# A change to a kernel

A Trainium2 kernel in raw Bass for eight cores. Each change is traced through the code before it is run; then its result is given, and at the end why.

## The inputs

From the reference program:

~~~python
D_MODEL = 1024
BATCH = 1
SEQ = 2048
DEPTH = 1
CONV_WIDTH = D_MODEL
CONV_K = 3
MLA_HEADS = 8
QK_NOPE = 128
QK_ROPE = 64
V_HEAD = 128
Q_LORA = 384
KV_LORA = 256
MLA_WIDTH = MLA_HEADS * V_HEAD
ROPE_THETA = 10000.0
Q_BLOCK = 128
EPS = 1e-6
_SEGMENTS = [CONV_WIDTH, CONV_WIDTH, CONV_WIDTH, CONV_WIDTH,
             Q_LORA, KV_LORA, QK_ROPE, MLA_WIDTH,
             D_MODEL, D_MODEL]
N_IN = int(sum(_SEGMENTS))
SPLIT_POINTS = [int(v) for v in np.cumsum(_SEGMENTS)[:-1]]
kernel_name = "hybrid_conv_mla_gated_merge"
_drawn_inputs = setup_inputs
def setup_inputs(seed: int = 0) -> dict:
    key = jax.random.key(seed)
    ks = jax.random.split(key, 20)
    f32 = jnp.float32
    def w(k, shape, fan_in):
        return jax.random.normal(k, shape, f32) * (fan_in ** -0.5)
    def gain(k, shape):
        return 1.0 + 0.01 * jax.random.normal(k, shape, f32)
    x = jax.random.normal(ks[0], (BATCH, SEQ, D_MODEL), f32)
    c = jax.random.normal(ks[1], (BATCH, D_MODEL), f32)
    positions = jnp.broadcast_to(jnp.arange(SEQ, dtype=jnp.int32)[None, :], (BATCH, SEQ))
    return {
        "x": x,
        "c": c,
        "positions": positions,
        "w_ada": w(ks[2], (DEPTH, D_MODEL, 3 * D_MODEL), D_MODEL) * 0.1,
        "b_ada": 0.01 * jax.random.normal(ks[3], (DEPTH, 3 * D_MODEL), f32),
        "g_pre": gain(ks[4], (DEPTH, D_MODEL)),
        "w_in": w(ks[5], (DEPTH, D_MODEL, N_IN), D_MODEL),
        "conv_w": w(ks[6], (DEPTH, CONV_K, CONV_WIDTH), CONV_K),
        "w_conv_out": w(ks[7], (DEPTH, CONV_WIDTH, D_MODEL), CONV_WIDTH),
        "g_q": gain(ks[8], (DEPTH, Q_LORA)),
        "w_uq": w(ks[9], (DEPTH, Q_LORA, MLA_HEADS * (QK_NOPE + QK_ROPE)), Q_LORA),
        "g_kv": gain(ks[10], (DEPTH, KV_LORA)),
        "w_ukv": w(ks[11], (DEPTH, KV_LORA, MLA_HEADS * (QK_NOPE + V_HEAD)), KV_LORA),
        "w_mla_out": w(ks[12], (DEPTH, MLA_WIDTH, D_MODEL), MLA_WIDTH),
        "w_out": w(ks[13], (DEPTH, D_MODEL, D_MODEL), D_MODEL),
        "g_post": gain(ks[14], (DEPTH, D_MODEL)),
    }
def setup_inputs(seed=0):
    import zlib
    import numpy as np
    out = dict(_drawn_inputs(seed))
    spreads = {}
    factors = {'b_ada': 5.474,
     'g_pre': 8.0,
     'g_q': 22.993,
     'w_uq': 6.15,
     'g_kv': 24.445,
     'w_ukv': 3.416,
     'w_mla_out': 3.444,
     'g_post': 64.0}
    for name, (base, spread) in spreads.items():
        noise = np.random.default_rng([zlib.crc32(name.encode()), seed]).standard_normal(out[name].shape)
        drawn = base * np.exp(spread * noise) if base else spread * noise
        out[name] = __import__('jax').numpy.asarray(drawn.astype(out[name].dtype))
    for name, factor in factors.items():
        out[name] = (out[name] * factor).astype(out[name].dtype)
    return out
~~~

## The kernel

This version passes the check below. Parts that the changes do not touch are left out, as marked.

~~~python
from contextlib import ExitStack
import numpy as np
import concourse.bass as bass
from concourse import mybir
CORES = 8
P = 128
SEQ, D = 2048, 1024
KD = D // P
SB = SEQ // P
RUN = P // CORES
OWN = SB * RUN
TB = OWN // P
CONV_K = 3
PAD = CONV_K - 1
HALO = SB * PAD
EXT = OWN + HALO
EXT_AT = [*range(0, EXT - P, P), EXT - P]
HEADS, NOPE, ROPE, VD = 8, 128, 64, 128
HALF = ROPE // 2
Q_LORA, KV_LORA = 384, 256
KQ, KL = Q_LORA // P, KV_LORA // P
KVW = KV_LORA + ROPE
EPS = 1e-6
ROPE_THETA = 10000.0
SCALE = float((NOPE + ROPE) ** -0.5)
MASKED = -3.0e38
CH = 512
# ... lines 28 to 31 left out
ACT = mybir.ActivationFunctionType
ALU = mybir.AluOpType
AX = mybir.AxisListType
C_BADA = 0
C_GPRE = C_BADA + 3 * KD
C_GQ = C_GPRE + KD
C_CONV = C_GQ + KQ
C_GPOST = C_CONV + CONV_K * KD
C_ROW = C_GPOST + KD
N_CST = C_ROW + 1
ROUND = 12582912.0
def _parts(x, bits, n):
    out = []
    for _ in range(n - 1):
        e = np.floor(np.log2(x))
        step = 2.0 ** (e - bits + 1)
        p = np.floor(x / step) * step
        out.append(float(p))
        x = x - p
    return out + [float(np.float32(x))]
TWO_PI = _parts(2.0 * np.pi, 8, 5)
TURN_STEPS = 2 + len(TWO_PI)
TAB_STEPS = 2 + 2 * (2 + len(TWO_PI)) + 1
TABLE = SB + TB
RAW = 4
RING, RING_F = 3, 5
AHEAD = 2
UNITS = []
TILES = []
FIRST = 5
START = FIRST + RING
ADA_RAW = 7
R_BANK, R_AT = FIRST - 1, 128
GKV_IN, HMASK_IN, INVF_IN = (D, KV_LORA), (D + KV_LORA, HALO), (D + KV_LORA + HALO, HALF)
ROWS = D + KV_LORA + HALO + HALF
START_LOADS = [({"x": "xt", "s": "scale", "t": "shift", "k": "kw", "o": "xo"}[w[0]], int(w[1:])) for w in
               ("s0 k0 x0 x1 s1 s2 x2 s3 x3 s4 k1 s5 x4 s6 x5 s7 x6 t0 t1 x7 t2 o0 o1 x8 t3 t4 x9 t5 t6 x10 t7 x11").split()]
def start_products():
    at = START_LOADS.index
    when = {(n, k): max(at(("xt", n)), at(("scale", k)) + 1, at(("kw", 2 * k // KD))) for n in range(FIRST) for k in range(KD)}
    return sorted(when, key=lambda p: (when[p], p[0], p[1]))
START_PRODUCTS = start_products()
START_FIRST, START_LAST = {}, {}
# ... lines 75 to 77 left out
EXTRA = {}
W_TILES = []
def _unit(kind, i, tile=None):
    if tile is not None and tile not in W_TILES:
        W_TILES.append(tile)
        TILES.append(tile)
    UNITS.append((kind, i, W_TILES.index(tile) if tile is not None else None))
def _behind(*work):
    EXTRA.setdefault(len(UNITS) - 1, []).append(work)
# ... lines 87 to 128 left out
    for pair in range(HEADS // 2):
# ... lines 130 to 138 left out
        if pair in (0, 2):
# ... lines 140 to 167 left out
M_A_BEHIND, GATE_B_BEHIND = ("w1", KQ + 7 * KD + 1), ("w1", KQ + 6 * KD + 5)
POS_BEHIND = ("xt", SB - 3)
TAB_UNITS = range(SB - 5, SB)
W_FINAL = len(W_TILES)
# ... lines 172 to 174 left out
UNIT_AT = {(kind, i): n for n, (kind, i, _) in enumerate(UNITS)}
TILE_AT = {t: s for s, t in enumerate(TILES)}
W_AT = {t: j for j, t in enumerate(W_TILES)}
LAST_USE = {}
for _n, (_, _, _j) in enumerate(UNITS):
    if _j is not None:
        LAST_USE[_j] = _n
N_UNITS = len(UNITS)
DEEP = 2 * RAW
DEEP_TO = TILE_AT[("w1", KQ + 5 * KD + 2)]
RAW_PLACE, RAW_TURN, RAW_BEFORE = {}, {}, {}
_held, _turn = {}, [0] * DEEP
for _s in range(FIRST, len(TILES)):
    _p = (_s - FIRST) % (DEEP if _s < DEEP_TO else RAW)
    RAW_PLACE[_s], RAW_TURN[_s], RAW_BEFORE[_s] = _p, _turn[_p], _held.get(_p)
    _held[_p] = _s
    _turn[_p] += 1
DEEP_LAST = max(W_AT[TILES[_s]] for _s in range(FIRST, DEEP_TO) if RAW_PLACE[_s] >= RAW and TILES[_s] in W_AT)
ROTARY = {}
for _kind, _i, _ in UNITS:
    if _kind == "qr":
        ROTARY[_i] = len(ROTARY)
def tile_width(t):
    kind = t[0]
    if kind in ("uq", "qr"):
        return 2 * Q_LORA
    return 1024
def latent_columns(i):
    n = ROPE if i == KL else P
    return slice(i * P, i * P + n), slice(i * D, i * D + KD * n), n
OL_PAIRS = [[], [0], [1], [2, 3]]
OL_EARLY = SB - 2
F_EARLY = 2
A_UNITS = [[0, 1, 2, 3], [4, 5], [6, 7]] + [[b] for b in range(8, SB)]
EXP_AHEAD = 2
CHUNKS, GROUPS = [], []
for _blocks in A_UNITS:
    _ch, _keys, _off = [], [], 0
# ... lines 213 to 220 left out
CHUNK_N, BANK_USE = {}, {}
_uses = [0] * 4
for _ch in CHUNKS:
    for _b, _c, _bank, _, _ in _ch:
        CHUNK_N[_b, _c] = len(CHUNK_N)
        BANK_USE[_b, _c] = (_bank, _uses[_bank])
        _uses[_bank] += 1
SCORE_USES = list(_uses)
SEGMENTS = {}
BLOCK_END = {}
for _u, _g in enumerate(GROUPS):
    for _i, _keys in enumerate(_g):
        for _b, _, _ in _keys:
# ... lines 234 to 236 left out
GROUP_N = {}
# ... lines 238 to 240 left out
GROUP_END = [max(s for (u, i, _), s in SEGMENTS.items() if GROUP_N[u, i] == n) for n in range(len(GROUP_N))]
def attention_steps():
    steps = [("scores", -1, i) for i in range(len(CHUNKS[0]))]
    late = []
# ... lines 245 to 247 left out
        late = []
# ... lines 249 to 262 left out
STEPS = attention_steps()
TURNS = {s[0:1] + s[1:]: n for n, s in enumerate(x for x in STEPS if x[0] in ("turn", "out"))}
P_LAST = {}
for _s, _n in TURNS.items():
    if _s[0] == "turn":
        P_LAST[_s[1]] = max(P_LAST.get(_s[1], 0), _n)
def build(nc, xo, xtok, pos, cst, crow, gkv, invf, hmask, wada, xall, xt, w1, kvw, uq, qr, uk, uv, mo, wo, out):
    with ExitStack() as ctx:
        sem = lambda name: ctx.enter_context(nc.semaphore(name))
        sems = lambda name, n: [sem(f"{name}{i}") for i in range(n)]
        psum = ctx.enter_context(nc.psum_tensor("psum", [P, 8, CH], F32))
        base = (nc.sbuf_base + 63) // 64 * 64
        def at(name, kib, shape, dt=F32):
            return nc.alloc_sbuf_tensor_at(name, [P] + list(shape), dt, offset=base + int(kib * 1024))
# ... lines 277 to 295 left out
        k_gain = at("k_gain", 2.59375, [KL])
# ... lines 297 to 300 left out
        top = at("top", 7.8125, [SB])
        neg_max = at("neg_max", 7.875, [SB])
        total = at("total", 7.9375, [SB])
        inverse = at("inverse", 8, [SB])
        R = 13.5625
        raw_a = at("raw", R, [RAW, 1024])
        R += 16
        w_hi = at("w_hi", R, [RING, 1024], F32R)
        w_lo = at("w_lo", R + 12, [RING, 1024], F32R)
        q_lat = at("q_lat", R + 24, [KQ, OWN])
        junk_l = at("junk_l", R + 27, [KV_LORA])
        rt_k = at("rt_k", R + 24, [4, 4, HALF])
        probs = at("probs", R, [2, SEQ])
# ... lines 314 to 323 left out
        zgate = at("zgate", R, [KD, OWN])
        ada_raw = [at(f"ada_raw{n}", R + kib, [D]) for n, kib in enumerate((-4, 0, 4, 56, 60, 64, 70 + 74))]
        R += 8
        raw_b = at("raw_b", R, [RAW, 1024])
        qd_hi = at("qd_hi", R, [HEADS, OWN], F32R)
        qd_lo = at("qd_lo", R + 8, [HEADS, OWN], F32R)
        o_lat = at("o_lat", R, [KL, HEADS, SB, RUN])
        R += 16
        x_raw = [at(f"x_raw{n}", R + 4 * n, [1024]) for n in range(4)]
        h_hi = at("h_hi", R, [KD, EXT], F32R)
        h_lo = at("h_lo", R + 9, [KD, EXT], F32R)
        kw_lo = at("kw_lo", R + 18, [KD, KVW], F32R)
        v_t = at("v_t", R + 18, [2, EXT])
# ... lines 337 to 379 left out
        kT_hi = at("kT_hi", R, [KL, SEQ], F32R)
        kT_lo = at("kT_lo", R + 16, [KL, SEQ], F32R)
        kn_hi = at("kn_hi", R + 32, [SB, KV_LORA], F32R)
        kn_lo = at("kn_lo", R + 48, [SB, KV_LORA], F32R)
        kr_hi = at("kr_hi", R + 64, [SEQ], F32R)
        kr_lo = at("kr_lo", R + 72, [SEQ], F32R)
        ol_hi = at("ol_hi", R, [KL, HEADS, OWN], F32R)
        ol_lo = at("ol_lo", R + 16, [KL, HEADS, OWN], F32R)
        o_g = at("o_g", R + 32, [HEADS, OWN])
        o_hi = at("o_hi", R + 40, [HEADS, OWN], F32R)
        o_lo = at("o_lo", R + 48, [HEADS, OWN], F32R)
        m_hi = at("m_hi", R + 56, [KD, OWN], F32R)
        m_lo = at("m_lo", R + 64, [KD, OWN], F32R)
        m_a2 = at("m_a2", R + 72, [KD, OWN])
        e_t = at("e_t", R + 32, [HEADS, OWN])
        sq_o = at("sq_o", R, [2, CH])
        m_a_d = nc.dram_tensor("m_a_d", (P, KD, OWN), F32)
        gate_b_d = nc.dram_tensor("gate_b_d", (P, KD, OWN), F32)
        cst_in = sem("cst_in")
        crow_in = sem("crow_in")
        row_in = sem("row_in")
        kw_scaled = sem("kw_scaled")
        lat_a = sem("lat_a")
        rope_a = sem("rope_a")
        xo_in = sems("xo_in", 2)
        x_in = sems("x_in", FIRST)
        pos_in = sem("pos_in")
        raw_in = sems("raw_in", DEEP)
        ada_in = sems("ada_in", ADA_RAW)
        ma_out = sem("ma_out")
        gb_out = sem("gb_out")
        ma_in = sem("ma_in")
        gb_in = sem("gb_in")
        xtok_in = sem("xtok_in")
# ... lines 414 to 464 left out
        s_full = sem("s_full")
# ... lines 466 to 469 left out
        t_free = sems("t_free", 2)
        pt_hi_r = sem("pt_hi_r")
        pv_done = sem("pv_done")
        iv_step = sem("iv_step")
        acc_free = sem("acc_free")
        ol_hi_r = sem("ol_hi_r")
        ol_lo_r = sem("ol_lo_r")
        f_full = sem("f_full")
        f_free = sems("f_free", 8)
        og_hi_r = sem("og_hi_r")
        og_lo_r = sem("og_lo_r")
        m_ready = sem("m_ready")
        m_hi_r = sem("m_hi_r")
# ... lines 483 to 490 left out
        def bank(n):
            return psum[:, n % 8, :]
        def wait_free(eng, n):
            eng.wait_ge(p_free[n % 8], n // 8 + 1)
        def free(ins, n):
            ins.then_inc(p_free[n % 8], 1)
        def unit(*key):
            return UNIT_AT[key]
        def w_split(j):
            if j < W_FINAL:
                slot = (j - FIRST) % RING
                return w_hi[:, slot, :], w_lo[:, slot, :]
            f = j - W_FINAL
            return f_hi[:, f % RING_F, :], f_lo[:, f % RING_F, :]
        def w_buffer_free(eng, j):
            f = j - W_FINAL - RING_F
            if j < START:
                return
            if j < W_FINAL:
                eng.wait_ge(p_full, LAST_USE[j - RING] + 1)
            elif f < 0:
                eng.wait_ge(s_full, len(CHUNK_N))
            elif f < 2:
                eng.wait_ge(f_full, (f + 1) * HEADS // 2)
            elif f < 2 + KD:
                eng.wait_ge(f_full, HEADS + f - 1)
            else:
                eng.wait_ge(wo_used, f - 2 - KD + 1)
        def raw_tile(s):
            place = RAW_PLACE[s]
            return raw_a[:, place, :] if place < RAW else raw_b[:, place - RAW, :]
        def tile_in(eng, t):
            if t[0] == "ada":
                eng.wait_ge(ada_in[t[1] % ADA_RAW], 16 * (t[1] // ADA_RAW + 1))
                return ada_raw[t[1] % ADA_RAW][:]
            s = TILE_AT[t]
            eng.wait_ge(raw_in[RAW_PLACE[s]], 16 * (RAW_TURN[s] + 1))
            return raw_tile(s)[:, 0:tile_width(t)]
        def stop_at(n):
            for m in range(n, -1, -1):
                if UNITS[m][2] is not None:
                    return TILE_AT[W_TILES[min(UNITS[m][2] + AHEAD, W_FINAL - 1)]]
        ACT_UNITS = {}
        for n, (kind, i, _) in enumerate(UNITS):
            if kind in ("v", "z", "zz", "kt", "q", "qrt", "qt"):
                ACT_UNITS[n] = len(ACT_UNITS) + 1
        def key_columns(k):
            half = 2 * D
            two = kw_raw[:, 0:half].rearrange("p (a k n) -> p a k n", a=KL, k=KD)[:, :, k, :]
            rope = kw_raw[:, half + k * ROPE:half + (k + 1) * ROPE]
            return (two, kw_s[:, k, 0:KV_LORA].rearrange("p (a n) -> p a n", a=KL)), (rope, kw_s[:, k, KV_LORA:])
        @blk.sync
        def _(sp):
            def load_ada(i):
                if i >= ADA_RAW:
                    sp.wait_ge(ada_done, i - ADA_RAW + 1)
                column = 2 * (i % KD) + (1 if i < KD else 0)
                sp.dma_start(ada_raw[i % ADA_RAW][:], wada[column]).then_inc(ada_in[i % ADA_RAW], 16)
            source = {"gate": wada, "stat": xall, "w1": w1, "xt": xt, "uq": uq, "qr": qr,
                      "uk": uk, "uv": uv, "mo": mo, "wo": wo}
            def load(s):
# ... lines 552 to 556 left out
                if RAW_BEFORE[s] is not None:
                    before = TILES[RAW_BEFORE[s]]
                    if before[0] == "gate":
                        sp.wait_ge(gate_done, before[1] + 1)
                    elif before[0] == "stat":
                        sp.wait_ge(stat_done, before[1] + 1)
                    else:
                        sp.wait_ge(wlo, W_AT[before] - FIRST + 1)
                n = {"gate": 2 * KD + i}.get(kind, i)
                sp.dma_start(raw_tile(s)[:, 0:tile_width(t)], source[kind][n]).then_inc(raw_in[place], 16)
            def load_rows():
                for row, (first, n) in ((gkv, GKV_IN), (hmask, HMASK_IN), (invf, INVF_IN)):
                    sp.dma_start(rows_in[0:1, first:first + n], row).then_inc(row_in, 16)
            def load_start(t):
                kind, i = t
                if kind in ("scale", "shift"):
                    load_ada(i + (KD if kind == "shift" else 0))
                elif kind == "kw":
                    for part in range(KL + 1):
                        _, part_i, width = latent_columns(part)
                        first = part_i.start + i * KD // 2 * width
                        cols = slice(first, first + KD // 2 * width)
                        sp.dma_start(kw_raw[:, cols], kvw[:, cols]).then_inc(kw_in[i], 16)
                elif kind == "xo":
                    rows = slice(i * KD // 2, (i + 1) * KD // 2)
# ... lines 582 to 591 left out
            for s, t in enumerate(TILES):
# ... lines 593 to 595 left out
                if t == POS_BEHIND:
                    sp.wait_ge(kw_lo_r, KD)
                    sp.wait_ge(p_full, FIRST)
                    sp.dma_start(pos_i[:], pos).then_inc(pos_in, 16)
                if t == M_A_BEHIND:
# ... lines 601 to 607 left out
                if t == ("mo", 1):
                    sp.wait_ge(s_full, len(CHUNK_N))
                    sp.wait_ge(ma_out, 16)
                    sp.dma_start(m_a2[:], m_a_d.ap()).then_inc(ma_in, 16)
                    sp.wait_ge(t_full, P_LAST[len(A_UNITS) - 2] + 1)
                    sp.wait_ge(gb_out, 16)
                    sp.dma_start(gate_b2[:], gate_b_d.ap()).then_inc(gb_in, 16)
                if t == ("wo", 1):
                    sp.wait_ge(t_full, P_LAST[len(A_UNITS) - 1] + 1)
                    sp.dma_start(x_own[:], xtok.rearrange("b p n -> p b n")).then_inc(xtok_in, 16)
            for tb in range(TB):
                for f in range(2):
                    sp.wait_ge(o_done, 2 * tb + f + 1)
                    sp.dma_start(out[tb, :, f * CH:(f + 1) * CH], o_fin[:, tb, f * CH:(f + 1) * CH]).then_inc(out_done, 16)
            sp.wait_ge(out_done, 16 * 2 * TB)
        def subtract(eng, out_, x, hi):
            return eng.tensor_tensor(out_, x, hi.bitcast(F32), ALU.subtract)
        def latents(heads, late):
            blocks = slice(OL_EARLY, SB) if late else slice(0, OL_EARLY)
            cols = slice(blocks.start * RUN, blocks.stop * RUN)
            return (o_lat[:, :, heads, blocks].rearrange("p a h b r -> p a h (b r)"),
                    ol_hi[:, :, heads, cols], ol_lo[:, :, heads, cols])
        def latents_low(eng, heads, part, signal):
            x, hi, lo = latents(heads, part == HEADS // 2)
            eng.wait_ge(ol_hi_r, part + 1)
            subtract(eng, lo, x, hi).then_inc(signal, 1)
        def two_heads(pair):
            return slice(2 * pair, 2 * pair + 2)
        def turned_rows(tb, half):
            return qr_s[:, 8 * tb:8 * tb + 8, 4 * half:4 * half + 4, :].rearrange("p b h r -> p b (h r)")
        def pair_rows(qt, a, pair):
            return qt[:, a, :, two_heads(pair), :].rearrange("p b h r -> p b (h r)")
        @blk.gpsimd
        def _(pool):
# ... lines 642 to 648 left out
            pool.iota(iota_f[:], pattern=[[1, P]], base=0, channel_multiplier=0,
                      allow_small_or_imprecise_dtypes=True).then_inc(ready, 1)
            def key_level():
                pool.wait_ge(st_step, 5)
                wait_free(pool, unit("kvb", KL))
                pool.tensor_tensor(lat_r[:], lat_r[:], r_tok[:].unsqueeze(2).to_broadcast([P, SB, ROPE]), ALU.mult)\
                    .then_inc(rope_a, 1)
                pool.wait_ge(rope_a, 1)
                pool.tensor_tensor(lat_r[:], lat_r[:], kv_bias[:, KV_LORA:].unsqueeze(1).to_broadcast([P, SB, ROPE]), ALU.add)\
                    .then_inc(rope_a, 1)
                pool.wait_ge(rope_a, 2)
# ... lines 660 to 680 left out
            def h_low(k):
                pool.wait_ge(hhi_ready, k + 1)
                subtract(pool, h_lo[:, k, :], h_f[:, k, :], h_hi[:, k, :]).then_inc(hlo_ready, 1)
# ... lines 684 to 689 left out
        def _(act):
# ... lines 691 to 695 left out
            def prepare(t):
                kind, i = t
                if kind == "stat":
                    x = tile_in(act, t)
                    act.activation(x, x, ACT.Square, accum_out=x_ss[:, i:i + 1]).then_inc(stat_done, 1)
                elif t in W_AT:
                    j = W_AT[t]
                    x = tile_in(act, t)
                    w_buffer_free(act, j)
                    act.activation(w_split(j)[0][:, 0:tile_width(t)], x, ACT.Copy).then_inc(whi, 1)
            def key_weight(k):
                act.wait_ge(kw_in[2 * k // KD], 48)
                act.wait_ge(col_step, k + 2)
                for raw, scaled in key_columns(k):
                    ins = act.activation(scaled, raw, ACT.Copy, scale=a_col[:, k:k + 1])
                ins.then_inc(kw_scaled, 1)
                act.wait_ge(kw_scaled, k + 1)
                act.activation(kw_hi[:, k, :], kw_s[:, k, :], ACT.Copy).then_inc(kw_hi_r, 1)
            def latent_out(b):
                act.wait_ge(p_full, b + 1)
                act.activation(lat[:, b, :], bank(b)[:, 0:KV_LORA], ACT.Copy)
                free(act.activation(lat_r[:, b, :], bank(b)[:, KV_LORA:KVW], ACT.Copy), b)
            def own_rows(first):
                act.wait_ge(xr_ready, 1 + first // (KD // 2))
                act.wait_ge(col_step, KD + 2)
                for k in range(first, first + 2):
                    act.activation(h_f[:, k, :], h_f[:, k, :], ACT.Identity, bias=ada[:, k:k + 1],
                                   scale=a_col[:, k:k + 1]).then_inc(hf_ready, 1)
                    act.wait_ge(hf_ready, k + 1)
                    act.activation(h_hi[:, k, :], h_f[:, k, :], ACT.Copy).then_inc(hhi_ready, 1)
# ... lines 726 to 741 left out
            def y_high(i):
                act.wait_ge(y_ready, i + 1)
                act.activation(y_hi[:, i, :], y_t[:, i % 2, :], ACT.Copy).then_inc(yhi_r, 1)
# ... lines 745 to 763 left out
            for n, (kind, i, _) in enumerate(UNITS):
# ... lines 765 to 826 left out
                elif kind == "kt":
# ... lines 828 to 830 left out
                    act.wait_ge(p_full, n + 1)
                    act.activation(dst, bank(n), ACT.Copy).then_inc(u_act, 1)
                elif kind == "q":
                    act.wait_ge(p_full, n + 1)
                    if i == 0:
                        act.wait_ge(wlo, DEEP_LAST - FIRST + 1)
                    act.activation(qd_hi[:, two_heads(i), :], bank(n).rearrange("p (h t) -> p h t", h=2), ACT.Copy).then_inc(u_act, 1)
                elif kind == "qrt":
                    tb, half = i
                    act.wait_ge(p_full, n + 1)
                    act.activation(turned_rows(tb, half), bank(n).rearrange("p (b n) -> p b n", b=8), ACT.Copy).then_inc(u_act, 1)
                elif kind == "qt":
                    pair, a = i
# ... lines 844 to 846 left out
                    act.activation(pair_rows(qt_hi, a, pair), bank(n).rearrange("p (b n) -> p b n", b=SB),
                                   ACT.Copy, scale=k_gain[:, a:a + 1]).then_inc(u_act, 1)
                for work in EXTRA.get(n, []):
                    key_extra(*work)
            def exponentials(u, first, end):
                for b, c, s_bank, off, w in CHUNKS[u][first:end]:
                    if c == 0:
                        act.wait_ge(nm_ready, b + 1)
                    if off == 0 and u >= 2:
                        act.wait_ge(t_full, P_LAST[u - 2] + 1)
                    act.activation(probs[:, u % 2, off:off + w], psum[:, s_bank, 0:w], ACT.Exp,
                                   bias=neg_max[:, b:b + 1], scale=SCALE,
                                   accum_out=row_sum[:, b, c:c + 1]).then_inc(s_free[s_bank], 1)
            exponentials(0, 0, len(CHUNKS[0]))
            for what, u, i in STEPS:
                if what == "turn":
                    k, g = TURNS[what, u, i], GROUP_N[u, i]
                    w = P * len(GROUPS[u][i])
                    act.wait_ge(t_full, k + 1)
                    if g >= 3:
                        act.wait_ge(pv_done, GROUP_END[g - 3] + 1)
                    act.activation(pt_hi[:, g % 3, 0:w], psum[:, 4 + k % 2, 0:w], ACT.Copy).then_inc(pt_hi_r, 1)
                    if len(A_UNITS[u]) == 1:
                        exponentials(u, i + EXP_AHEAD, i + EXP_AHEAD + 1)
                    if u == len(A_UNITS) - 1:
                        act.wait_ge(s_full, len(CHUNK_N))
                        early = TURNS["out", u - 1, OL_EARLY - 1]
                        act.wait_ge(t_free[early % 2], early // 2 + 1)
                        for pair in OL_PAIRS[i]:
                            x, hi, _ = latents(two_heads(pair), False)
                            act.activation(hi, x, ACT.Copy).then_inc(ol_hi_r, 1)
                        if i == HEADS // 2 - 1:
                            for f in range(F_EARLY):
                                prepare(W_TILES[W_FINAL + f])
                elif what == "out":
                    k = TURNS[what, u, i]
                    act.wait_ge(t_full, k + 1)
                    for a in range(KL):
                        ins = act.activation(o_lat[:, a, :, i, :],
                                             psum[:, 4 + k % 2, a * P:(a + 1) * P].rearrange("p (h r) -> p h r", r=RUN),
                                             ACT.Copy, scale=k_gain[:, a:a + 1])
                    ins.then_inc(t_free[k % 2], 1)
                elif what == "softmax" and u + 1 < len(A_UNITS):
                    exponentials(u + 1, 0, EXP_AHEAD if len(A_UNITS[u + 1]) == 1 else len(CHUNKS[u + 1]))
            act.wait_ge(pv_done, len(SEGMENTS))
            act.wait_ge(t_free[(len(TURNS) - 1) % 2], (len(TURNS) + 1) // 2)
            x, hi, _ = latents(slice(0, HEADS), True)
            act.activation(hi, x, ACT.Copy).then_inc(ol_hi_r, 1)
            for f in range(F_EARLY, 4):
                prepare(W_TILES[W_FINAL + f])
            for h in range(HEADS):
                act.wait_ge(f_free[h % 4], h // 4 + 1)
                act.activation(o_hi[:, h, :], o_g[:, h, :], ACT.Copy).then_inc(og_hi_r, 1)
            prepare(W_TILES[W_FINAL + 4])
            for n in range(KD):
                prepare(W_TILES[W_FINAL + RING_F + n])
                act.wait_ge(m_ready, n + 1)
                act.activation(m_hi[:, n, :], m_a2[:, n, :], ACT.Copy).then_inc(m_hi_r, 1)
            for j in range(W_FINAL + RING_F + KD, len(W_TILES)):
                prepare(W_TILES[j])
            act.activation(o_t[:, 0, 3:4], ones[:, 0:1], ACT.Sqrt)
            for tb in range(TB):
                for f in range(2):
                    q = 2 * tb + f
                    act.wait_ge(o_full, q + 1)
                    if q >= 2:
                        act.wait_ge(o_sq_r, q - 1)
                    act.activation(sq_o[:, f, :], psum[:, q, :], ACT.Square, accum_out=o_ss[:, tb, f:f + 1]).then_inc(o_sq_r, 1)
                act.wait_ge(o_step, 6 * tb + 2)
                act.activation(o_t[:, tb, 1:2], o_t[:, tb, 0:1], ACT.Sqrt).then_inc(o_root, 1)
        @blk.vector
        def _(dve):
            def newton(r, root, mean, step, done):
                dve.reciprocal(r, root).then_inc(step, 1)
                dve.wait_ge(step, done + 1)
                dve.scalar_tensor_tensor(out=root, in0=r, scalar=-0.5, in1=r, op0=ALU.mult, op1=ALU.mult).then_inc(step, 1)
                dve.wait_ge(step, done + 2)
                dve.tensor_tensor(root, root, mean, ALU.mult).then_inc(step, 1)
                dve.wait_ge(step, done + 3)
                dve.scalar_tensor_tensor(out=r, in0=root, scalar=1.5, in1=r, op0=ALU.add, op1=ALU.mult).then_inc(step, 1)
                dve.wait_ge(step, done + 4)
# ... lines 928 to 930 left out
            def modulation(t, column):
                x = tile_in(dve, t)
                dve.scalar_tensor_tensor(out=x, in0=x, scalar=1.0, in1=c_row[:], op0=ALU.mult, op1=ALU.mult,
                                         accum_out=ada[:, column:column + 1])\
                   .then_inc(ada_done if t[0] == "ada" else gate_done, 1)
            def prepare(t):
                kind, i = t
                if kind == "gate":
                    modulation(t, 2 * KD + i)
                elif t in W_AT:
                    j = W_AT[t]
                    cols = slice(0, tile_width(t))
                    hi, lo = w_split(j)
                    dve.wait_ge(whi, j - FIRST + 1)
                    subtract(dve, lo[:, cols], raw_tile(TILE_AT[t])[:, cols], hi[:, cols]).then_inc(wlo, 1)
            dve.tensor_scalar(scale_b[:], consts[:, C_BADA + KD:C_BADA + 2 * KD], 1.0, None, ALU.add).then_inc(col_step, 1)
            dve.wait_ge(col_step, 1)
            def tree(half):
                rows = squares[:, half * KD // 2:(half + 1) * KD // 2, :]
                dve.wait_ge(sq_ready, half + 1)
                dve.tensor_tensor(rows[:, 0:2, :], rows[:, 0:2, :], rows[:, 2:4, :], ALU.add).then_inc(sqs_ready, 1)
                dve.wait_ge(sqs_ready, 2 * half + 1)
                dve.tensor_tensor(rows[:, 0, :], rows[:, 0, :], rows[:, 1, :], ALU.add).then_inc(sqs_ready, 1)
                if half:
                    dve.wait_ge(sqs_ready, 4)
                    dve.tensor_tensor(squares[:, 0, :], squares[:, 0, :], squares[:, KD // 2, :], ALU.add).then_inc(sqs_ready, 1)
            def own_root():
                dve.wait_ge(ss_ready, 1)
                dve.tensor_scalar(r_o[:, 0, :], psum[:, R_BANK, 0:len(EXT_AT)], 1.0 / D, EPS, ALU.mult, ALU.add).then_inc(ro_step, 1)
                dve.wait_ge(ro_root, 1)
                newton(r_o[:, 2, :], r_o[:, 1, :], r_o[:, 0, :], ro_step, 1)
                for b in range(len(EXT_AT)):
                    ins = dve.tensor_scalar(r_diag[:, b, :], ident[:], r_o[:, 2, b:b + 1], None, ALU.mult)
                ins.then_inc(ro_step, 1)
            def normed(half):
                rows = slice(half * KD // 2, (half + 1) * KD // 2)
                dve.wait_ge(rb_ready, 1)
                dve.tensor_tensor(h_f[:, rows, :], h_f[:, rows, :],
                                  psum[:, R_BANK, R_AT:R_AT + EXT].unsqueeze(1).to_broadcast([P, KD // 2, EXT]),
                                  ALU.mult).then_inc(xr_ready, 1)
            def shift(first, end):
                for k in range(first, end):
                    modulation(("ada", KD + k), k)
                if end == KD:
                    dve.wait_ge(ada_done, 2 * KD)
                    dve.tensor_tensor(ada[:, 0:KD], ada[:, 0:KD], consts[:, C_BADA:C_BADA + KD], ALU.add).then_inc(col_step, 1)
                    dve.wait_ge(col_step, KD + 2)
            def key_low(k):
                dve.wait_ge(kw_hi_r, k + 1)
                subtract(dve, kw_lo[:, k, :], kw_s[:, k, :], kw_hi[:, k, :]).then_inc(kw_lo_r, 1)
# ... lines 981 to 997 left out
            def y_low(i):
                dve.wait_ge(yhi_r, i + 1)
                subtract(dve, y_lo[:, i, :], y_t[:, i % 2, :], y_hi[:, i, :]).then_inc(ylo_r, 1)
# ... lines 1001 to 1203 left out
            def row_maximum(u, i):
                b, c, s_bank, _, w = CHUNKS[u][i]
                dve.wait_ge(s_full, CHUNK_N[b, c] + 1)
                dve.tensor_reduce(row_max[:, b, c:c + 1], psum[:, s_bank, 0:w], AX.X, ALU.max).then_inc(mx_step, 1)
                maxima[0] += 1
                if c < b // 4:
# ... lines 1210 to 1212 left out
                if c > 0:
                    most = top[:, b:b + 1]
                    dve.tensor_reduce(most, row_max[:, b, 0:c + 1], AX.X, ALU.max).then_inc(mx_step, 1)
                    maxima[0] += 1
                    dve.wait_ge(mx_step, maxima[0])
                dve.tensor_scalar(neg_max[:, b:b + 1], most, -SCALE, None, ALU.mult).then_inc(nm_ready, 1)
            def normalise(b):
                for c in range(b // 4 + 1):
                    s_bank, use = BANK_USE[b, c]
                    dve.wait_ge(s_free[s_bank], use + 1)
                dve.tensor_reduce(total[:, b:b + 1], row_sum[:, b, 0:b // 4 + 1], AX.X, ALU.add).then_inc(iv_step, 1)
                dve.wait_ge(iv_step, 2 * b + 1)
                dve.reciprocal(inverse[:, b:b + 1], total[:, b:b + 1]).then_inc(iv_step, 1)
                dve.wait_ge(iv_step, 2 * b + 2)
                dve.wait_ge(pv_done, BLOCK_END[b] + 1)
                if b >= 4:
                    dve.wait_ge(t_full, [k for s, k in TURNS.items() if s[0] == "out" and s[2] == b - 4][0] + 1)
                dve.tensor_scalar(o_n[:, b % 4, :], psum[:, 6 + b % 2, 0:KV_LORA], inverse[:, b:b + 1], None,
                                  ALU.mult).then_inc(acc_free, 1)
            for what, u, i in STEPS:
                if what == "scores":
                    row_maximum(u + 1, i)
                elif what == "turn":
                    k, g = TURNS[what, u, i], GROUP_N[u, i]
                    w = P * len(GROUPS[u][i])
                    dve.wait_ge(pt_hi_r, g + 1)
                    subtract(dve, pt_lo[:, g % 3, 0:w], psum[:, 4 + k % 2, 0:w], pt_hi[:, g % 3, 0:w]).then_inc(t_free[k % 2], 1)
                    if u == len(A_UNITS) - 1:
                        for pair in OL_PAIRS[i]:
                            latents_low(dve, two_heads(pair), pair, ol_lo_r)
                elif what == "sum":
                    for b, j, _ in GROUPS[u][i]:
                        if j == b:
                            normalise(b)
            def gated_low(h):
                dve.wait_ge(og_hi_r, h + 1)
                subtract(dve, o_lo[:, h, :], o_g[:, h, :], o_hi[:, h, :]).then_inc(og_lo_r, 1)
            def gated(h):
                dve.wait_ge(f_full, h + 1)
                dve.tensor_tensor(o_g[:, h, :], psum[:, h % 4, 0:OWN], zgate[:, h, :], ALU.mult).then_inc(f_free[h % 4], 1)
            for f in range(F_EARLY):
                prepare(W_TILES[W_FINAL + f])
            latents_low(dve, slice(0, HEADS // 2), HEADS // 2, ol_lo_r)
            latents_low(dve, slice(HEADS // 2, HEADS), HEADS // 2, ol_lo_r)
            for h in range(HEADS):
                gated(h)
                if h in (1, 3):
                    prepare(W_TILES[W_FINAL + F_EARLY + h // 2])
                if h >= 1:
                    gated_low(h - 1)
            gated_low(HEADS - 1)
            prepare(W_TILES[W_FINAL + 4])
            def merged_low(n):
                dve.wait_ge(m_hi_r, n + 1)
                subtract(dve, m_lo[:, n, :], m_a2[:, n, :], m_hi[:, n, :]).then_inc(m_lo_r, 1)
            for n in range(KD):
                prepare(W_TILES[W_FINAL + RING_F + n])
# ... lines 1270 to 1272 left out
                dve.wait_ge(ma_in, 16)
                dve.tensor_tensor(e_t[:, n, :], psum[:, 4 + n % 4, 0:OWN], gate_b2[:, n, :], ALU.mult).then_inc(f_free[4 + n % 4], 1)
                dve.wait_ge(f_free[4 + n % 4], n // 4 + 1)
                dve.tensor_tensor(m_a2[:, n, :], m_a2[:, n, :], e_t[:, n, :], ALU.add).then_inc(m_ready, 1)
# ... lines 1277 to 1282 left out
            for tb in range(TB):
                st = lambda n: o_t[:, tb, n:n + 1]
                def gained(f):
                    half = slice(f * CH, (f + 1) * CH)
                    dve.wait_ge(o_sq_r, 2 * tb + f + 1)
                    dve.tensor_tensor(o_fin[:, tb, half], psum[:, 2 * tb + f, :], gg[:, half], ALU.mult).then_inc(o_gained, 1)
                dve.wait_ge(o_sq_r, 2 * tb + 1)
                dve.tensor_scalar(st(0), o_ss[:, tb, 0:1], 1.0 / D, EPS, ALU.mult, ALU.add).then_inc(o_step, 1)
# ... lines 1291 to 1304 left out
        def _(pe):
            def passes(out_, a, b, start, stop):
                pe.matmul(out_, a[0], b[1], start=start, stop=False)
                pe.matmul(out_, a[1], b[0], start=False, stop=False)
                return pe.matmul(out_, a[0], b[0], start=False, stop=stop)
# ... lines 1310 to 1321 left out
            def own_sums():
                pe.wait_ge(sqs_ready, 5)
                wait_free(pe, R_BANK)
                for b, first in enumerate(EXT_AT):
                    ins = pe.matmul(psum[:, R_BANK, b:b + 1], squares[:, 0, first:first + P], ones[:, 0:1], start=True, stop=True,
                                    skip_group_check=True)
                ins.then_inc(ss_ready, 1)
            def own_roots():
                pe.wait_ge(ro_step, 6)
                for b, first in enumerate(EXT_AT):
                    new = EXT_AT[b - 1] + P - first if b else 0
                    ins = pe.matmul(psum[:, R_BANK, R_AT + first + new:R_AT + first + P], ones[:], r_diag[:, b, new:], start=True,
                                    stop=True, skip_group_check=True)
                ins.then_inc(rb_ready, 1)
            def split_ready(j):
                pe.wait_ge(wlo, j - FIRST + 1)
            def columns(pair, k, n=P):
                return tuple(x[:, k * n:(k + 1) * n] for x in pair)
# ... lines 1340 to 1434 left out
            for what, u, i in STEPS:
                if what == "scores":
# ... lines 1437 to 1448 left out
                    if last:
                        if b == 0:
                            pe.wait_ge(ready, 7)
                        ins = pe.matmul(o[:, w - P:w], ident_b[:], mask_b[:], start=False, stop=True)
                    ins.then_inc(s_full, 1)
                elif what == "turn":
                    k = TURNS[what, u, i]
                    if k >= 2:
                        pe.wait_ge(t_free[k % 2], k // 2)
                    for m, (b, key, off) in enumerate(GROUPS[u][i]):
                        s_bank, use = BANK_USE[b, key // 4]
# ... lines 1460 to 1463 left out
                elif what == "sum":
                    k, g = TURNS["turn", u, i], GROUP_N[u, i]
                    pe.wait_ge(t_free[k % 2], k // 2 + 1)
                    keys = GROUPS[u][i]
                    for m, (b, key, _) in enumerate(keys):
# ... lines 1469 to 1473 left out
                        if m + 1 == len(keys) or keys[m + 1][0] != b:
                            ins.then_inc(pv_done, 1)
                elif what == "out":
                    k = TURNS[what, u, i]
                    pe.wait_ge(t_free[k % 2], k // 2)
                    pe.wait_ge(acc_free, i + 1)
                    for a in range(KL):
# ... lines 1481 to 1484 left out
            for s in range(2):
                pe.wait_ge(t_free[s], (len(TURNS) + 1 - s) // 2)
            pe.wait_ge(acc_free, SB)
            for h in range(HEADS):
                j = W_FINAL + h // 4
                split_ready(j)
                if h in (0, HEADS // 2):
                    pe.wait_ge(ol_lo_r, HEADS // 2 + 1 + h // (HEADS // 2))
                if h >= 4:
                    pe.wait_ge(f_free[h % 4], h // 4)
                for a in range(KL):
                    ins = passes(psum[:, h % 4, 0:OWN], columns(w_split(j), KL * (h % 4) + a),
                                 (ol_hi[:, a, h, :], ol_lo[:, a, h, :]), a == 0, a == KL - 1)
                ins.then_inc(f_full, 1)
# ... lines 1499 to 1526 left out
def kernel(x, c, positions, w_ada, b_ada, g_pre, w_in, conv_w, w_conv_out, g_q, w_uq, g_kv, w_ukv,
# ... lines 1528 to 1532 left out
    def cols(v, n):
        return _np.ascontiguousarray(v.reshape(n, P).T)
    def tiles(w):
        k, n = w.shape
        return w.reshape(k // P, P, n // P, P).transpose(2, 1, 0, 3).reshape(n // P, P, k)
# ... lines 1538 to 1572 left out
    for core in range(CORES):
        own = (_np.arange(SB)[:, None] * P + core * RUN + _np.arange(RUN)).reshape(-1)
        halo = (_np.arange(SB)[:, None] * P + core * RUN - PAD + _np.arange(PAD)).reshape(-1)
        at = _np.concatenate([own, _np.maximum(halo, 0)])
# ... lines 1577 to 1589 left out
    for name, a in maps[0].items():
        args[name] = nc.dram_tensor(f"in_{name}", a.shape, _mybir.dt.from_np(a.dtype), kind="ExternalInput").ap()
    out = nc.dram_tensor("out", (TB, P, D), F32, kind="ExternalOutput").ap()
# ... lines 1593 to 1597 left out
~~~

## The check

Each version is built for the chip and then run in the instruction-level simulator with its race detector on. The run must end, and the outputs must be finite and agree with the reference within bounds. A version can fail by a data race, a semaphore race, a deadlock, NaN or inf, wrong values, a read of memory that it has not written, or a refusal by the build. The simulator fills memory that was never written with NaN and refuses most reads of bytes that still belong to an earlier tile.

## Change 1, to the kernel above

~~~diff
--- before.py
+++ after.py
@@ -183,13 +183,15 @@
 DEEP = 2 * RAW
 DEEP_TO = TILE_AT[("w1", KQ + 5 * KD + 2)]
 RAW_PLACE, RAW_TURN, RAW_BEFORE = {}, {}, {}
-_held, _turn = {}, [0] * DEEP
+RAW_F = 8
+FINAL = TILE_AT[W_TILES[W_FINAL]]
+_held, _turn = {}, [0] * (DEEP + RAW_F)
 for _s in range(FIRST, len(TILES)):
-    _p = (_s - FIRST) % (DEEP if _s < DEEP_TO else RAW)
+    _p = DEEP + (_s - FINAL) % RAW_F if _s >= FINAL else (_s - FIRST) % (DEEP if _s < DEEP_TO else RAW)
     RAW_PLACE[_s], RAW_TURN[_s], RAW_BEFORE[_s] = _p, _turn[_p], _held.get(_p)
     _held[_p] = _s
     _turn[_p] += 1
-DEEP_LAST = max(W_AT[TILES[_s]] for _s in range(FIRST, DEEP_TO) if RAW_PLACE[_s] >= RAW and TILES[_s] in W_AT)
+DEEP_LAST = max(W_AT[TILES[_s]] for _s in range(FIRST, DEEP_TO) if RAW <= RAW_PLACE[_s] and TILES[_s] in W_AT)
 ROTARY = {}
 for _kind, _i, _ in UNITS:
     if _kind == "qr":
@@ -202,8 +204,6 @@
 def latent_columns(i):
     n = ROPE if i == KL else P
     return slice(i * P, i * P + n), slice(i * D, i * D + KD * n), n
-OL_PAIRS = [[], [0], [1], [2, 3]]
-OL_EARLY = SB - 2
 F_EARLY = 2
 A_UNITS = [[0, 1, 2, 3], [4, 5], [6, 7]] + [[b] for b in range(8, SB)]
 EXP_AHEAD = 2
@@ -304,6 +304,7 @@
         inverse = at("inverse", 8, [SB])
         R = 13.5625
         raw_a = at("raw", R, [RAW, 1024])
+        ol_lo = at("ol_lo", R, [KL, HEADS, OWN], F32R)
         R += 16
         w_hi = at("w_hi", R, [RING, 1024], F32R)
         w_lo = at("w_lo", R + 12, [RING, 1024], F32R)
@@ -327,7 +328,7 @@
         raw_b = at("raw_b", R, [RAW, 1024])
         qd_hi = at("qd_hi", R, [HEADS, OWN], F32R)
         qd_lo = at("qd_lo", R + 8, [HEADS, OWN], F32R)
-        o_lat = at("o_lat", R, [KL, HEADS, SB, RUN])
+        ol_hi = at("ol_hi", R, [KL, HEADS, OWN], F32R)
         R += 16
         x_raw = [at(f"x_raw{n}", R + 4 * n, [1024]) for n in range(4)]
         h_hi = at("h_hi", R, [KD, EXT], F32R)
@@ -383,8 +384,7 @@
         kn_lo = at("kn_lo", R + 48, [SB, KV_LORA], F32R)
         kr_hi = at("kr_hi", R + 64, [SEQ], F32R)
         kr_lo = at("kr_lo", R + 72, [SEQ], F32R)
-        ol_hi = at("ol_hi", R, [KL, HEADS, OWN], F32R)
-        ol_lo = at("ol_lo", R + 16, [KL, HEADS, OWN], F32R)
+        raw_f = at("raw_f", R, [RAW_F, 1024])
         o_g = at("o_g", R + 32, [HEADS, OWN])
         o_hi = at("o_hi", R + 40, [HEADS, OWN], F32R)
         o_lo = at("o_lo", R + 48, [HEADS, OWN], F32R)
@@ -392,7 +392,7 @@
         m_lo = at("m_lo", R + 64, [KD, OWN], F32R)
         m_a2 = at("m_a2", R + 72, [KD, OWN])
         e_t = at("e_t", R + 32, [HEADS, OWN])
-        sq_o = at("sq_o", R, [2, CH])
+        sq_o = at("sq_o", R + 32, [2, CH])
         m_a_d = nc.dram_tensor("m_a_d", (P, KD, OWN), F32)
         gate_b_d = nc.dram_tensor("gate_b_d", (P, KD, OWN), F32)
         cst_in = sem("cst_in")
@@ -404,7 +404,7 @@
         xo_in = sems("xo_in", 2)
         x_in = sems("x_in", FIRST)
         pos_in = sem("pos_in")
-        raw_in = sems("raw_in", DEEP)
+        raw_in = sems("raw_in", DEEP + RAW_F)
         ada_in = sems("ada_in", ADA_RAW)
         ma_out = sem("ma_out")
         gb_out = sem("gb_out")
@@ -473,7 +473,6 @@
         iv_step = sem("iv_step")
         acc_free = sem("acc_free")
         ol_hi_r = sem("ol_hi_r")
-        ol_lo_r = sem("ol_lo_r")
         f_full = sem("f_full")
         f_free = sems("f_free", 8)
         og_hi_r = sem("og_hi_r")
@@ -518,6 +517,8 @@
                 eng.wait_ge(wo_used, f - 2 - KD + 1)
         def raw_tile(s):
             place = RAW_PLACE[s]
+            if place >= DEEP:
+                return raw_f[:, place - DEEP, :]
             return raw_a[:, place, :] if place < RAW else raw_b[:, place - RAW, :]
         def tile_in(eng, t):
             if t[0] == "ada":
@@ -562,6 +563,8 @@
                         sp.wait_ge(stat_done, before[1] + 1)
                     else:
                         sp.wait_ge(wlo, W_AT[before] - FIRST + 1)
+                elif place >= DEEP:
+                    sp.wait_ge(s_full, len(CHUNK_N))
                 n = {"gate": 2 * KD + i}.get(kind, i)
                 sp.dma_start(raw_tile(s)[:, 0:tile_width(t)], source[kind][n]).then_inc(raw_in[place], 16)
             def load_rows():
@@ -622,15 +625,10 @@
             sp.wait_ge(out_done, 16 * 2 * TB)
         def subtract(eng, out_, x, hi):
             return eng.tensor_tensor(out_, x, hi.bitcast(F32), ALU.subtract)
-        def latents(heads, late):
-            blocks = slice(OL_EARLY, SB) if late else slice(0, OL_EARLY)
-            cols = slice(blocks.start * RUN, blocks.stop * RUN)
-            return (o_lat[:, :, heads, blocks].rearrange("p a h b r -> p a h (b r)"),
-                    ol_hi[:, :, heads, cols], ol_lo[:, :, heads, cols])
-        def latents_low(eng, heads, part, signal):
-            x, hi, lo = latents(heads, part == HEADS // 2)
-            eng.wait_ge(ol_hi_r, part + 1)
-            subtract(eng, lo, x, hi).then_inc(signal, 1)
+        def out_columns(x, a, b):
+            return x[:, a, :, b * RUN:(b + 1) * RUN]
+        def turned_out(k, a):
+            return psum[:, 4 + k % 2, a * P:(a + 1) * P].rearrange("p (h r) -> p h r", r=RUN)
         def two_heads(pair):
             return slice(2 * pair, 2 * pair + 2)
         def turned_rows(tb, half):
@@ -868,30 +866,16 @@
                     act.activation(pt_hi[:, g % 3, 0:w], psum[:, 4 + k % 2, 0:w], ACT.Copy).then_inc(pt_hi_r, 1)
                     if len(A_UNITS[u]) == 1:
                         exponentials(u, i + EXP_AHEAD, i + EXP_AHEAD + 1)
-                    if u == len(A_UNITS) - 1:
-                        act.wait_ge(s_full, len(CHUNK_N))
-                        early = TURNS["out", u - 1, OL_EARLY - 1]
-                        act.wait_ge(t_free[early % 2], early // 2 + 1)
-                        for pair in OL_PAIRS[i]:
-                            x, hi, _ = latents(two_heads(pair), False)
-                            act.activation(hi, x, ACT.Copy).then_inc(ol_hi_r, 1)
-                        if i == HEADS // 2 - 1:
-                            for f in range(F_EARLY):
-                                prepare(W_TILES[W_FINAL + f])
+                    if u == len(A_UNITS) - 1 and 1 <= i <= F_EARLY:
+                        prepare(W_TILES[W_FINAL + i - 1])
                 elif what == "out":
                     k = TURNS[what, u, i]
                     act.wait_ge(t_full, k + 1)
                     for a in range(KL):
-                        ins = act.activation(o_lat[:, a, :, i, :],
-                                             psum[:, 4 + k % 2, a * P:(a + 1) * P].rearrange("p (h r) -> p h r", r=RUN),
-                                             ACT.Copy, scale=k_gain[:, a:a + 1])
-                    ins.then_inc(t_free[k % 2], 1)
+                        act.activation(out_columns(ol_hi, a, i), turned_out(k, a), ACT.Copy,
+                                       scale=k_gain[:, a:a + 1]).then_inc(ol_hi_r, 1)
                 elif what == "softmax" and u + 1 < len(A_UNITS):
                     exponentials(u + 1, 0, EXP_AHEAD if len(A_UNITS[u + 1]) == 1 else len(CHUNKS[u + 1]))
-            act.wait_ge(pv_done, len(SEGMENTS))
-            act.wait_ge(t_free[(len(TURNS) - 1) % 2], (len(TURNS) + 1) // 2)
-            x, hi, _ = latents(slice(0, HEADS), True)
-            act.activation(hi, x, ACT.Copy).then_inc(ol_hi_r, 1)
             for f in range(F_EARLY, 4):
                 prepare(W_TILES[W_FINAL + f])
             for h in range(HEADS):
@@ -1237,23 +1221,25 @@
                     w = P * len(GROUPS[u][i])
                     dve.wait_ge(pt_hi_r, g + 1)
                     subtract(dve, pt_lo[:, g % 3, 0:w], psum[:, 4 + k % 2, 0:w], pt_hi[:, g % 3, 0:w]).then_inc(t_free[k % 2], 1)
-                    if u == len(A_UNITS) - 1:
-                        for pair in OL_PAIRS[i]:
-                            latents_low(dve, two_heads(pair), pair, ol_lo_r)
+                    if u == len(A_UNITS) - 1 and i >= len(GROUPS[u]) - F_EARLY:
+                        prepare(W_TILES[W_FINAL + i - len(GROUPS[u]) + F_EARLY])
                 elif what == "sum":
                     for b, j, _ in GROUPS[u][i]:
                         if j == b:
                             normalise(b)
+                elif what == "out":
+                    k = TURNS[what, u, i]
+                    for a in range(KL):
+                        dve.wait_ge(ol_hi_r, KL * i + a + 1)
+                        ins = dve.scalar_tensor_tensor(out=out_columns(ol_lo, a, i), in0=turned_out(k, a), scalar=k_gain[:, a:a + 1],
+                                                       in1=out_columns(ol_hi, a, i).bitcast(F32), op0=ALU.mult, op1=ALU.subtract)
+                    ins.then_inc(t_free[k % 2], 1)
             def gated_low(h):
                 dve.wait_ge(og_hi_r, h + 1)
                 subtract(dve, o_lo[:, h, :], o_g[:, h, :], o_hi[:, h, :]).then_inc(og_lo_r, 1)
             def gated(h):
                 dve.wait_ge(f_full, h + 1)
                 dve.tensor_tensor(o_g[:, h, :], psum[:, h % 4, 0:OWN], zgate[:, h, :], ALU.mult).then_inc(f_free[h % 4], 1)
-            for f in range(F_EARLY):
-                prepare(W_TILES[W_FINAL + f])
-            latents_low(dve, slice(0, HEADS // 2), HEADS // 2, ol_lo_r)
-            latents_low(dve, slice(HEADS // 2, HEADS), HEADS // 2, ol_lo_r)
             for h in range(HEADS):
                 gated(h)
                 if h in (1, 3):
@@ -1488,8 +1474,6 @@
             for h in range(HEADS):
                 j = W_FINAL + h // 4
                 split_ready(j)
-                if h in (0, HEADS // 2):
-                    pe.wait_ge(ol_lo_r, HEADS // 2 + 1 + h // (HEADS // 2))
                 if h >= 4:
                     pe.wait_ge(f_free[h % 4], h // 4)
                 for a in range(KL):
~~~

### Trace

1. Hunks in order.
   - Tiles from `FINAL` on get places 8 to 15 (`DEEP + (_s - FINAL) % RAW_F`). `DEEP_LAST` is reworded.
   - `OL_PAIRS` and `OL_EARLY` go.
   - `ol_lo` moves over `raw_a`. `ol_hi` takes the bytes of `o_lat`. `raw_f` takes the bytes of the old `ol_hi` and `ol_lo`, which lie over `kT_hi` and `kT_lo`. `sq_o` moves to R+32.
   - `raw_in` grows to 16 semaphores. `ol_lo_r` goes.
   - `raw_tile` and `load` learn the new places, with a wait on `s_full`.
   - `latents` and `latents_low` give way to `out_columns` and `turned_out`.
   - ACT: early weight preparation moves to turns 1 and 2 of the last unit. "out" writes `ol_hi` and increments `ol_hi_r` once per `a`. The final latent copy goes.
   - DVE: preparation moves to the last two turns. A new "out" branch writes `ol_lo` and now makes the `t_free` increment.
   - PE: the `ol_lo_r` wait goes.

2. Places. For `_s = FINAL` the place is 8, for FINAL+7 it is 15, and FINAL+8 returns to 8 with turn 1 and `RAW_BEFORE = FINAL`. The first eight have no predecessor and take `sp.wait_ge(s_full, len(CHUNK_N))`. The ninth takes the `wlo` wait of tile `W_FINAL`. `raw_tile` slices `raw_f[:, place - DEEP, :]`, 0 to 7, inside 8 x 1024 fp32 = 32 KiB. Below `DEEP_TO` places remain 0 to 7, so `DEEP_LAST` keeps its value. The list tail that defines the final tiles (lines 172-174) is unseen. These indices close.

3. Do the DMAs into `raw_f` overwrite keys still needed? The 32 KiB cover `kT_hi` (16) and `kT_lo` (16) exactly, and stop before `kn_hi` at R+32. The old ACT writes of `ol_hi` there had the same guard, all scores done. SP now waits for it directly, and later SP loads follow in SP order. Values use `kn`, which is untouched. Closed by the `s_full` wait.

4. `ol_lo` over `raw_a`: 2*8*256*4 = 16 KiB, the size of `raw_a`. Its writer is DVE in "out". Non-final tiles in `raw_a` were last read by DVE's own subtract or modulation, or by ACT earlier in ACT order than the `ol_hi_r` increment DVE waits on. Their DMAs were waited for through `raw_in`. No final tile enters `raw_a` any more. `ol_hi` has the bytes, the writer (ACT) and the moment that `o_lat` had. Both close.

5. `sq_o` at R+32 is 4 KiB over `o_g` and `e_t`. ACT writes it after `o_full`. The output product depends on `m_lo`, which depends on `m_hi_r` and `m_ready`, whose increment sits on the last read of `e_t`; `o_g` was finished before. Leaving it at R would have hit `raw_f`. Closed by `m_ready`.

6. Can preparation deadlock? ACT at last-unit turn 1 first runs `exponentials(u, 3, 4)`, then waits for `raw_in`, which waits for every score. The removed ACT code waited for the same `s_full` count at turn 0, so scores do not depend on later ACT work. DVE at turn 2 waits for `whi` from ACT's turn 1, and at turn 3 for that of turn 2. SP's further waits at `("mo", 1)` come after uv tiles 0 and 1. No cycle appears.
   `f_lo` slots 0 and 1 are now written during attention rather than after it. Where `f_lo` lies is in the omitted allocations. A printed guard, `elif f < 0: eng.wait_ge(s_full, len(CHUNK_N))`, covers both halves, `f_lo` through DVE's wait on `whi`; the bytes beneath cannot be checked.

7. `t_free` and the removed `ol_lo_r`. Every `k` increments `t_free[k % 2]` once: turns on DVE, outs now on DVE after `a = 1`. PE waits for both parities in full before the `uv` products, so all `ol_lo` writes precede it, and DVE's waits on `ol_hi_r` bring in all `ol_hi` writes. DVE is a strict FIFO, so the increment after `a = 1` follows `a = 0`. The removed PE wait is covered.

8. Counts: out 0 waits for 1 and 2, out 7 for 15 and 16, out 15 for 31 and 32; ACT increments twice per out. This needs outs in ascending order. `attention_steps` is partly left out, but PE's `acc_free, i + 1` wait needs the same order.

9. Operand legality of the `scalar_tensor_tensor`: `in0` is PSUM fp32 [128, 8, 16], `in1` is `ol_hi` in SBUF viewed as fp32, the scalar is a [128, 1] column of `k_gain`, and the output is SBUF. There is one PSUM tensor input, and all operands start at partition 0. ACT's scaled value is rounded into `ol_hi`, and DVE forms the same product minus that. Legal and numerically consistent.

10. Who reads bank `4 + k % 2` during "out", and when? ACT runs:
    `act.activation(out_columns(ol_hi, a, i), turned_out(k, a), ...).then_inc(ol_hi_r, 1)` for `a = 0`, then `a = 1`.
    For out 0, `a = 0` reads columns 0:128 and on completion sets `ol_hi_r` to 1. ACT then reads columns 128:256 of that bank for `a = 1`, with no wait between.
    DVE runs `dve.wait_ge(ol_hi_r, KL * i + a + 1)`; with `i = 0, a = 0` this passes at 1. DVE then reads `turned_out(k, 0)`, columns 0:128 of the same bank, on all 128 partitions. Its wait for 2 stands only in front of its second read.
    So ACT's `a = 1` read and DVE's `a = 0` read share bank and quadrants. Is there another edge? ACT has no wait on DVE in this branch, and PE's `t_full` precedes both. Nothing orders them.

11. Do two reads matter? The Trainium skill's PSUM page states that two engines on one bank and quadrant collide, ScalarE read with VectorE read included, even at disjoint columns, and that colliding reads mostly return wrong data. Other printed places keep these reads apart: turns through `pt_hi_r`, and `gained` through `o_sq_r` after ACT's square. In turns ACT reads the bank once and DVE waits for that read, so the form there is safe; here DVE's first wait covers only the first of ACT's two reads of the bank, and that opens the gap.

12. Is it certain? The lack of order holds for all sixteen outs. Actual overlap occurs whenever DVE already waits at the out step: ACT's second copy starts as its first ends, just as DVE is released. Outs 1, 8 and 15 repeat the pattern with waits 3, 17 and 31.

13. Weighing. Space, slots, removed waits, counts and operand rules close on the printed lines. The unseen place of `f_lo` remains a small doubt and lies at the end of attention. The unordered ACT and DVE reads of bank 4 or 5 are met at the first out. The forecast is a PSUM bank conflict, reported as a data race.

Verdict before the run: it fails with a data race (chance of passing: 14 in 100).

### Result

The version failed with a data race.

~~~text
PsumBankConflict: PSUM bank conflict (core 0): DVE READ(psum) and the earlier Activation READ(psum) both use PSUM bank 5, partitions 0-31, and nothing orders them: the earlier instruction is Activation instruction #329 and engine DVE is only synchronized with Activation instructions through #328.
Prior Instruction I-1335 : ACT Activation out=[dt.float32r@ol_hi_105_set+2048:[[4096, 128], [256, 8], [1, 16]]] in=[dt.float32@psum_set+2688:[[4096, 128], [1, 128]], 0, dt.float32@k_gain_68_set+1:[[2, 128], [1, 1]], 0] func=ActivationFunctionType.Copy  update:S[ol_hi_r]++1
Current Instruction I-2474 : DVE TensorScalarPtr wait:S[ol_hi_r]>=1 out=[dt.float32r@ol_lo_78_set:[[4096, 128], [256, 8], [1, 16]]] in=[dt.float32@psum_set+2560:[[4096, 128], [1, 128]], dt.float32@k_gain_68_set:[[2, 128], [1, 1]], dt.float32@ol_hi_105_set:[[4096, 128], [256, 8], [1, 16]]] op0=AluOpType.mult reverse0=False op1=AluOpType.subtract reverse1=False apply_transpose=False is_tensor_scalar_addr=False is_scalar_tensor_tensor=True is_tensor_tensor_scan=False negate_second_output=False 
~~~

## Trying a fix

Step 10 found it. Offset 2688 = 5 * 512 + 128 is ACT's `a = 1` read (#329); 2560 is DVE's `a = 0` read, released by `S[ol_hi_r]>=1`, hence only through #328. DVE must await both ACT increments before its first read.

~~~diff
--- before.py
+++ after.py
@@ -1230,6 +1230,6 @@
                 elif what == "out":
                     k = TURNS[what, u, i]
+                    dve.wait_ge(ol_hi_r, KL * (i + 1))
                     for a in range(KL):
-                        dve.wait_ge(ol_hi_r, KL * i + a + 1)
                         ins = dve.scalar_tensor_tensor(out=out_columns(ol_lo, a, i), in0=turned_out(k, a), scalar=k_gain[:, a:a + 1],
                                                        in1=out_columns(ol_hi, a, i).bitcast(F32), op0=ALU.mult, op1=ALU.subtract)
~~~

Out 0 now waits for 2 and out 15 for 32, exactly ACT's totals, so both ACT reads end before DVE touches the bank. PE rewrites that bank only after DVE's `t_free` increment, and ACT needs nothing from DVE between its two copies, so no cycle arises. No space changes. The remaining risk is a second fault behind this one: the unseen bytes of `f_lo`, now written during the last unit, or another left-out allocation. That leaves a pass likely. Chance of passing: 83 in 100.

The patched version passed the check.

The run confirms that waiting for both ACT copies orders the bank's reads and that no further fault shows in the simulator; the patched version was not run on a chip. The patch cures the fault. It gives up DVE's first read beside ACT's second copy, an overlap the bank does not allow, and keeps the whole space change. It is not the only place to mend: one increment of `ol_hi_r`, on ACT's second copy alone, with DVE waiting for `i + 1`, would order the same reads.

## Why change 1 failed

The deciding rule is the Trainium skill's on PSUM: two engines on one bank and quadrant at once collide, even when both read and at disjoint columns.

In the kernel before the change, DVE did not read the result of an "out" step from PSUM; ACT alone evacuated it to `o_lat` and freed the bank.

On a chip the overlap would raise `PSUM_COLLISION` and mostly corrupt the reads, by the skill's measurements; this kernel was not run there.

The trace in hindsight. Step 10 decided it, with step 11 giving the rule.

Step 8 is false where it says of outs in ascending order that "PE's `acc_free, i + 1` wait needs the same order". That wait counts how many times `normalise` has run; it does not force the order of outs, which is settled in the left-out part of `attention_steps`. The counts 1, 2, 15, 16, 31 and 32 are right.

Step 6 left open what lies under `f_lo`. The patched version keeps that early preparation and passed, so the simulator finds no fault there.

To carry over. Where two engines access the same PSUM bank and 32-partition quadrant, check that something orders every such pair of accesses, reads against reads included; disjoint columns of the bank do not help. If one engine evacuates the bank in several instructions and a second engine reads it afterwards, the second engine's first wait must cover the last of those instructions that touches the quadrant, not merely the one whose result it consumes.
